# A change to a kernel

A Trainium2 kernel in Tile for eight cores. Each change is traced through the code before it is run; then its result is given, and at the end why.

## The inputs

From the reference program:

~~~python
D_MODEL = 2048
BATCH = 1
SEQ = 256
DEPTH = 2
CHUNK = 64
N_MIXERS = 2
N_A = (DEPTH + N_MIXERS - 1) // N_MIXERS
N_B = DEPTH // N_MIXERS
NORM_EPS = 1e-6
SGU_BLOCK = 128
SGU_WIDTH = 2 * D_MODEL
SGU_GROUPS = 16
SGU_GROUP_DIM = SGU_WIDTH // SGU_GROUPS
MLA_HEADS = 16
Q_LORA_RANK = 448
KV_LORA_RANK = 512
QK_NOPE_DIM = 128
QK_ROPE_DIM = 64
V_HEAD_DIM = 128
MLA_WIDTH = MLA_HEADS * V_HEAD_DIM
ROPE_THETA = 10000.0
Q_BLOCK = 128
kernel_name = "hybrid_sgu_mla_adaln_sandwich"
_drawn_inputs = setup_float32
def setup_float32(seed: int = 0) -> dict:
    key = jax.random.key(0)
    ks = jax.random.split(key, 17)
    f32 = jnp.float32
    D = D_MODEL
    def nrm(k, shape, s):
        return jax.random.normal(k, shape, f32) * s
    def gain(k, shape):
        return 1.0 + 0.05 * jax.random.normal(k, shape, f32)
    mla_in_cols = Q_LORA_RANK + KV_LORA_RANK + QK_ROPE_DIM + MLA_WIDTH
    return {
        'x': nrm(ks[0], (BATCH, SEQ, D), 1.0),
        'c': nrm(ks[1], (BATCH, D), 1.0),
        'ada_w': nrm(ks[2], (DEPTH, D, 3 * D), 0.5 * D ** -0.5),
        'ada_b': nrm(ks[3], (DEPTH, 3 * D), 0.01),
        'pre_g': gain(ks[4], (DEPTH, D)),
        'post_g': gain(ks[5], (DEPTH, D)),
        'sgu_w_in': nrm(ks[6], (N_A, D, 3 * SGU_WIDTH), D ** -0.5),
        'sgu_norm_g': gain(ks[7], (N_A, SGU_WIDTH)),
        'sgu_w_s': nrm(ks[8], (N_A, SGU_GROUPS, SGU_BLOCK, SGU_BLOCK), SGU_BLOCK ** -0.5),
        'sgu_b_s': gain(ks[9], (N_A, SGU_GROUPS, SGU_BLOCK)),
        'sgu_w_out': nrm(ks[10], (N_A, SGU_WIDTH, D), SGU_WIDTH ** -0.5),
        'mla_w_in': nrm(ks[11], (N_B, D, mla_in_cols), D ** -0.5),
        'mla_q_norm_g': gain(ks[12], (N_B, Q_LORA_RANK)),
        'mla_kv_norm_g': gain(ks[13], (N_B, KV_LORA_RANK)),
        'mla_w_uq': nrm(ks[14], (N_B, Q_LORA_RANK, MLA_HEADS * (QK_NOPE_DIM + QK_ROPE_DIM)), Q_LORA_RANK ** -0.5),
        'mla_w_ukv': nrm(ks[15], (N_B, KV_LORA_RANK, MLA_HEADS * (QK_NOPE_DIM + V_HEAD_DIM)), KV_LORA_RANK ** -0.5),
        'mla_w_out': nrm(ks[16], (N_B, MLA_WIDTH, D), MLA_WIDTH ** -0.5),
    }
def setup_float32(seed=0):
    import zlib
    import numpy as np
    out = dict(_drawn_inputs(seed))
    spreads = {}
    factors = {'ada_b': 3.098,
     'sgu_norm_g': 5.971,
     'sgu_b_s': 4.974,
     'mla_q_norm_g': 8.0,
     'mla_kv_norm_g': 3.875}
    for name, (base, spread) in spreads.items():
        noise = np.random.default_rng([zlib.crc32(name.encode()), seed]).standard_normal(out[name].shape)
        drawn = base * np.exp(spread * noise) if base else spread * noise
        out[name] = __import__('jax').numpy.asarray(drawn.astype(out[name].dtype))
    for name, factor in factors.items():
        out[name] = (out[name] * factor).astype(out[name].dtype)
    return out
def setup_inputs():
    return {k: jnp.asarray(v).astype(jnp.bfloat16) for k, v in setup_float32(0).items()}
~~~

## The kernel

This version passes the check below.

~~~python
from concourse.replica_groups import get_cc_xor_peer_info
import numpy as np
import ml_dtypes
import concourse.bass as bass
from concourse import mybir
from concourse.masks import make_identity
BF = mybir.dt.bfloat16
F32 = mybir.dt.float32
ALU = mybir.AluOpType
ACTF = mybir.ActivationFunctionType
AX = mybir.AxisListType
ALL8 = ("core_a", "core_b", "hbm")
EPS = 1e-6
SYNC = mybir.DependencyInfo(mybir.DependencyClass.Sync, mybir.DependencyReason.DATA)
GROUP = [list(range(8))]
def input_shard_spec():
    return {
        "sgu_norm_g": (None, ALL8),
        "sgu_w_s": (None, ALL8, None, None),
        "sgu_b_s": (None, ALL8, None),
        "sgu_w_out": (None, ALL8, None),
        "mla_w_uq": (None, None, ALL8),
        "mla_w_ukv": (None, None, ALL8),
        "mla_w_out": (None, None, ALL8),
    }
def rope_tables():
    inv = 10000.0 ** (-np.arange(0, 64, 2, dtype=np.float32) / 64.0)
    ang = np.arange(256, dtype=np.float32)[None, :] * inv[:, None]
    cos, sin = np.cos(ang), np.sin(ang)
    eye = np.eye(32)
    spread = [np.concatenate([eye] * 4, 1), np.concatenate([-eye, eye, -eye, eye], 1)]
    return np.concatenate([cos, sin, *spread], 1).astype(ml_dtypes.bfloat16)
def core_tables():
    t = np.zeros((128, 8, 10), np.float32)
    p = np.arange(128)
    for r in range(8):
        q = (r < 3) | ((r == 3) & (p < 64))
        k = ((r == 3) & (p >= 64)) | ((r > 3) & (r < 7)) | ((r == 7) & (p < 64))
        t[:, r, 0], t[:, r, 1] = q, k
        t[:, r, 2 + r] = np.where(q, 192.0 ** -0.5, 1.0)
    return t.reshape(128, 80)
def token_tables():
    return np.eye(128, dtype=np.float32).astype(ml_dtypes.bfloat16)
def row_tables():
    t = np.zeros((16, 131), np.float32)
    t[1::2, 0:128] = 1
    t[0::2, 128] = 1
    t[1::2, 129] = 1
    t[0, 130], t[1, 130] = 1 / 448, 1 / 512
    return t
def kernel(tc, ins, outs):
    nc = tc.nc
    ET = mybir.EngineType
    with tc.manual_schedule(engines={ET.SP, ET.Pool, ET.PE, ET.DVE, ET.Activation}):
        with tc.sbuf_pool(name="sb", bufs=1) as sb, tc.psum_pool(name="pp", bufs=8) as pp:
            body(tc, nc, ins, outs[0], sb, pp)
def body(tc, nc, ins, out, sb, pp):
    dve, act, gp, pe, sp = nc.vector, nc.scalar, nc.gpsimd, nc.tensor, nc.sync
    def ps(shape, dt=F32):
        return pp.tile(shape, dt, name="ps", tag="ps")
    def T(shape, dt, name, tag=None, bufs=None):
        return sb.tile(shape, dt, name=name, tag=tag or name, **({"bufs": bufs} if bufs else {}))
    def after(a, b):
        tc.add_manual_dep(a.ins, b.ins.name, SYNC, reason="pace loads behind exchanges")
    pm0 = T([128, 4], F32, "pm0"); mg0 = T([128, 8, 4], F32, "mg0")
    pmA = T([128, 2], F32, "pmA"); mgA = T([128, 8, 2], F32, "mgA")
    pmS = T([128, 2], F32, "pmS"); mgS = T([128, 8, 2], F32, "mgS")
    pmH = T([128, 2], F32, "pmH"); mgH = T([128, 8, 2], F32, "mgH")
    r1a = [T([128, 8, 16], F32, "r1a%d" % b) for b in range(2)]
    st = T([128, 4], F32, "st"); sta = T([128, 8, 4], F32, "sta")
    rv = [[T([128, 8, 128], BF, "rv%d%d" % (b, h)) for h in range(2)] for b in range(2)]
    h2o = [T([128, 256], BF, "h2o%d" % b) for b in range(2)]
    h2x = T([128, 9, 256], BF, "h2x")
    h2a = [h2x[:, 0:8], T([128, 8, 256], BF, "h2a1")]
    cqo = [T([128, 128], BF, "cqo%d" % b) for b in range(2)]
    cqa = [T([128, 8, 128], BF, "cqa%d" % b) for b in range(2)]
    ko = [T([2, 256], BF, "ko%d" % b) for b in range(2)]
    ka = [T([16, 256], BF, "ka%d" % b) for b in range(2)]
    oo = [[T([128, 128], BF, "oo%d%d" % (b, h)) for h in range(2)] for b in range(2)]
    oa = [[T([128, 8, 128], BF, "oa%d%d" % (b, h)) for h in range(2)] for b in range(2)]
    x1a = T([128, 4, 8, 128], BF, "x1a")
    x1h = [x1a[:, e] for e in range(4)]
    yo = [[T([128, 128], BF, "yo%d%d" % (b, e)) for e in range(2)] for b in range(2)]
    ya = [T([128, 2, 8, 128], BF, "ya%d" % b) for b in range(2)]
    yh = [[ya[b][:, e] for e in range(2)] for b in range(2)]
    so = [T([128, 2], F32, "so%d" % b) for b in range(2)]
    sa = [T([128, 8, 2], F32, "sa%d" % b) for b in range(2)]
    shared = [mg0, mgA, mgS, mgH, *r1a, sta, *rv[0], *rv[1], *h2a, *cqa, *ka, *oa[0], *oa[1], *sa]
    for t in ya:
        dve.memset(t[:], 0.0)
    cc_cm = tc.collective(replica_groups=GROUP, shared_outs=[t[:] for t in shared + ya + [x1a]], sems=len(shared) + 8)
    cc = cc_cm.__enter__()
    sem_of = {id(t): s for t, s in zip(shared + yh[0] + yh[1] + x1h, cc.sems)}
    def gather(dst, src, pattern="R p f -> S p R f", sizes=None):
        ap = dst if isinstance(dst, bass.AP) else dst[:]
        n = cc.remote_dma_broadcast_einops(ap, src, remote_sem=sem_of[id(dst)], repeat=pattern, sizes=sizes)
        cc.wait_inc(sem_of[id(dst)], n, acquire=[ap])
    def to_first(dst, src, slot=lambda ap, r: ap[:, r]):
        ap = dst if isinstance(dst, bass.AP) else dst[:]
        sem = sem_of[id(dst)]
        for arm in tc.SwitchCoreId([mybir.EngineType.Pool], n=128):
            r = arm.logical % 8
            peers = [get_cc_xor_peer_info(arm.logical ^ k, r ^ k, node_id_4=arm.node_id_4) for k in range(8)]
            me = peers[0]
            cc.remote_dma(slot(ap, r), src, remote_sem=sem, pid=me.peer_pid, routing_id=me.peer_routing_id, dma_engine_mask=me.peer_dma_mask)
            if r == 0:
                cc.wait_inc(sem, sum(p.peer_dma_mask.bit_count() for p in peers), acquire=[ap])
    def a2a(dst, src):
        n = cc.remote_dma_broadcast_einops(dst[:], src, remote_sem=sem_of[id(dst)], rearrange="R P S F -> S P R F")
        cc.wait_inc(sem_of[id(dst)], n, acquire=[dst[:]])
    xt = T([128, 2, 2048], BF, "xt", tag="xt")
    xv = ins["x"][0].rearrange("(b t) d -> t b d", b=2)
    for b in range(2):
        sp.dma_start(out=xt[:, b], in_=xv[:, b])
    ctr = T([16, 128], BF, "ctr")
    act.dma_start(out=ctr[:], in_=ins["c"].rearrange("o (j p) -> (o j) p", p=128))
    act.preload_act_table_set("gelu_and_others")
    pid = sp.partition_id()
    loads = []
    def load(out_, in_, gate=None, depth=3):
        d = sp.dma_start(out=out_, in_=in_)
        if len(loads) >= depth:
            after(d, loads[-depth])
        if gate is not None:
            after(d, gate)
        loads.append(d)
        return d
    sel = T([128, 16], BF, "sel")
    sp.dma_start(out=sel[:], in_=nc.inline_tensor(token_tables(), name="tok_tab")[:, bass.ds(pid * 16, 16)])
    ident = T([128, 128], BF, "ident")
    make_identity(nc, ident[:])
    ad_src = [ins["ada_w"][i].rearrange("(j p) (q c) -> p j q c", p=128, q=3) for i in range(2)]
    ada0 = []
    prr = T([24, 128], BF, "prr")
    for q in range(4):
        t = T([128, 4, 2, 256], BF, "ada0_%d" % q, tag="ada", bufs=6)
        for e in range(2):
            load(t[:, :, e], ad_src[0][:, 4 * q:4 * q + 4, e, bass.ds(pid * 256, 256)], depth=8)
        ada0.append(t)
    pid_p = gp.partition_id()
    for e in range(2):
        gp.dma_start(out=prr[6 * e:6 * e + 6], in_=ins["ada_b"].rearrange("l (q c) -> (l q) c", q=3)[:, bass.ds(pid_p * 256 + e * 128, 128)])
    for i, n in enumerate(("pre_g", "post_g")):
        for e in range(2):
            gp.dma_start(out=prr[12 + 4 * i + 2 * e:14 + 4 * i + 2 * e], in_=ins[n][:, bass.ds(pid_p * 256 + e * 128, 128)])
    gp.dma_start(out=prr[20:24], in_=ins["sgu_norm_g"].rearrange("l (r p) -> (l r) p", p=128))
    nhalf = T([128, 2], F32, "nhalf")
    gp.memset(nhalf[:], -0.5)
    ones = T([128, 128], BF, "ones")
    gp.memset(ones[:], 1.0)
    epc = T([128, 1], F32, "epc")
    gp.memset(epc[:], EPS)
    ctp = ps([128, 1024], BF)
    pe.transpose(ctp[:, 0:16], ctr[:], ident[0:16, 0:16])
    cond = T([128, 16], BF, "cond")
    cth = T([128, 16], F32, "cth")
    chf = T([128, 16], F32, "chf")
    act.activation(cth[:], ctp[:, 0:16], ACTF.Tanh, scale=0.5)
    dve.tensor_scalar(chf[:], ctp[:, 0:16], 0.5, None, ALU.mult)
    dve.scalar_tensor_tensor(cond[:], cth[:], 1.0, chf[:], ALU.add, ALU.mult)
    ssq = T([128, 4], F32, "ssq")
    scr = T([128, 2048], BF, "scr")
    rsx = T([128, 2], F32, "rsx")
    xn = T([128, 2, 2048], BF, "xn", tag="xn")
    def x_sq(b):
        act.activation(scr[:, 0:1024], xt[:, b, 0:1024], ACTF.Square, accum_out=ssq[:, 2 * b:2 * b + 1])
        dve.scalar_tensor_tensor(scr[:, 1024:2048], xt[:, b, 1024:2048], 1.0, xt[:, b, 1024:2048], ALU.mult, ALU.mult, accum_out=ssq[:, 2 * b + 1:2 * b + 2])
    def x_rs(b):
        dve.tensor_tensor(rsx[:, b:b + 1], ssq[:, 2 * b:2 * b + 1], ssq[:, 2 * b + 1:2 * b + 2], ALU.add)
        dve.tensor_scalar(rsx[:, b:b + 1], rsx[:, b:b + 1], 1.0 / 2048, EPS, ALU.mult, ALU.add)
        gp.tensor_tensor(rsx[:, b:b + 1], rsx[:, b:b + 1], nhalf[:, 0:1], ALU.pow)
    def x_nm(b):
        dve.tensor_scalar(xn[:, b], xt[:, b], rsx[:, b:b + 1], None, ALU.mult)
    x_sq(0); x_rs(0); x_sq(1); x_nm(0); x_rs(1); x_nm(1)
    pt = ps([128, 1024], BF)
    pa = ps([128, 4])
    warm = ps([128, 512])
    hps = [ps([128, 4, 256], BF) for _ in range(4)]
    def x_tr(b, j0, j1):
        for j in range(j0, j1):
            pe.transpose(hps[j // 4][:, j % 4, b * 128:(b + 1) * 128], xn[:, b, j * 128:(j + 1) * 128], ident[:])
    def ada_mv(q):
        for jj in range(4):
            j = 4 * q + jj
            for e in range(4):
                last = pe.matmul(pa[:, e:e + 1], lhsT=ada0[q][:, jj, e // 2, (e % 2) * 128:(e % 2) * 128 + 128], rhs=cond[:, j:j + 1], start=(j == 0 and e == 0), stop=(j == 15 and e == 3))
        return last
    xoT = T([128, 2, 16, 16], BF, "xoT")
    pxo = ps([128, 2, 16, 16])
    def x_own(b):
        for j in range(16):
            pe.matmul(pxo[:, b, j], lhsT=xt[:, b, j * 128:(j + 1) * 128], rhs=sel[:], start=True, stop=True)
    x_own(0); x_own(1)
    act.activation(xoT[:], pxo[:], ACTF.Copy)
    ada_mv(0)
    x_tr(0, 0, 16)
    ada_mv(1)
    x_tr(1, 0, 8)
    ada_mv(2)
    par = T([128, 24], F32, "par")
    pe.transpose(pt[:, 0:24], prr[:], ident[0:24, 0:24])
    dve.tensor_copy(par[:], pt[:, 0:24])
    bia = par[:, 0:12].rearrange("p (e l q) -> p l q e", e=2, l=2)
    gns = par[:, 12:20].rearrange("p (n e l) -> p n l e", n=2, e=2)
    sgn = par[:, 20:24]
    for l in range(2):
        dve.tensor_scalar(bia[:, l, 1], bia[:, l, 1], 1.0, None, ALU.add)
    mod0_ready = ada_mv(3)
    dve.tensor_tensor(pm0[:].rearrange("p (q e) -> p q e", q=2), pa[:].rearrange("p (q e) -> p q e", q=2), bia[:, 0, 0:2], ALU.add)
    dve.tensor_tensor(pm0[:, 2:4], pm0[:, 2:4], gns[:, 0, 0], ALU.mult)
    gather(mg0, pm0[:])
    x_tr(1, 8, 16)
    def keep_warm(n):
        for i in range(n):
            pe.matmul(warm[:], lhsT=ident[:], rhs=xn[:, 0, 0:512], start=(i == 0), stop=(i == n - 1))
    keep_warm(2)
    wv_src = ins["sgu_w_in"][0].rearrange("(j p) c -> p j c", p=128)
    win = [T([128, 16, 512], BF, "win%d" % i) for i in range(3)]
    def load_win(i, q, gate=None):
        load(win[i][:, 4 * q:4 * q + 4], wv_src[:, 4 * q:4 * q + 4, bass.ds(pid * 512 + i * 4096, 512)], gate)
    load_win(1, 0)
    wsr = T([128, 2, 128], BF, "wsr")
    bsb = T([128, 2, 128], BF, "bsb")
    sp.dma_start(out=wsr[:], in_=ins["sgu_w_s"][0].rearrange("g t s -> t g s"))
    sp.dma_start(out=bsb[:].rearrange("p g t -> p (g t)"), in_=ins["sgu_b_s"].rearrange("o g t -> o (g t)").broadcast_to([128, 256]))
    load_win(1, 1, mod0_ready)
    load_win(1, 2)
    load_win(1, 3)
    for q in range(4):
        load_win(0, q)
    for q in range(4):
        load_win(2, q)
    ctab = T([128, 10], F32, "ctab")
    sp.dma_start(out=ctab[:], in_=nc.inline_tensor(core_tables(), name="core_tab")[:, bass.ds(pid * 10, 10)])
    rtabs = T([32, 768], BF, "rtabs")
    sp.dma_start(out=rtabs[:], in_=nc.inline_tensor(rope_tables(), name="rope_tab")[:])
    rtab = T([16, 131], F32, "rtab")
    sp.dma_start(out=rtab[:], in_=nc.inline_tensor(row_tables(), name="row_tab")[:])
    wo = T([128, 4, 2048], BF, "wo")
    wo_src = ins["sgu_w_out"][0].rearrange("(c p) d -> p c d", p=128)
    for q in range(4):
        load(wo[:, q], wo_src[:, q])
    adr = {}
    def load_adr(n, gate=None):
        l, q = [(0, 2), (1, 0), (1, 1), (1, 2)][n]
        for e in range(2):
            adr[n, e] = T([128, 8, 256], BF, "adr%d%d" % (n, e), tag="ada", bufs=6)
            load(adr[n, e][:], ad_src[l][:, 8 * e:8 * e + 8, q, bass.ds(pid * 256, 256)], gate if e == (n == 1) else None, depth=(3, 3, 3, 5)[n])
    for n in (0, 2):
        load_adr(n)
    rtb = T([16, 130], BF, "rtb")
    pe_dup = T([128, 128], BF, "pe_dup")
    pe_swp = T([128, 128], BF, "pe_swp")
    gp.memset(pe_dup[0:64], 0.0)
    gp.memset(pe_swp[0:64], 0.0)
    for h in range(2):
        o = 64 * h
        gp.tensor_copy(pe_dup[64:128, o:o + 64], ident[64:128, 64:128])
        gp.tensor_copy(pe_swp[64:128, o:o + 32], ident[64:128, 96:128])
        gp.tensor_copy(pe_swp[64:128, o + 32:o + 64], ident[64:128, 64:96])
    qr = T([128, 2, 256], BF, "qr")
    kr = T([128, 2, 256], BF, "kr")
    gp.memset(qr[:], 0.0)
    gp.memset(kr[:], 0.0)
    for h in range(2):
        for b in range(2):
            m = 64 * (1 - h) + 32 * b
            gp.memset(qr[m:m + 1, h, 128 * b:128 * b + 64], 1.0)
            gp.memset(kr[m:m + 1, h, 128 * b + 64:128 * b + 128], -1e30)
    gcr = T([8, 128], BF, "gcr")
    gp.memset(gcr[:], 1.0)
    gq, gk = ins["mla_q_norm_g"], ins["mla_kv_norm_g"]
    gp.dma_start(out=gcr[0:3], in_=gq[:, 0:384].rearrange("o (s p) -> (o s) p", p=128))
    gp.dma_start(out=gcr[3:4, 0:64], in_=gq[:, 384:448])
    gp.dma_start(out=gcr[3:4, 64:128], in_=gk[:, 0:64])
    gp.dma_start(out=gcr[4:7], in_=gk[:, 64:448].rearrange("o (s p) -> (o s) p", p=128))
    gp.dma_start(out=gcr[7:8, 0:64], in_=gk[:, 448:512])
    hT = T([128, 16, 256], BF, "hT")
    for j in range(16):
        src = hps[j // 4][:, j % 4, :]
        r, e = j // 2, j % 2
        if j % 2 == 0:
            dve.tensor_scalar(hT[:, j], src, mg0[:, r, 2 + e:3 + e], mg0[:, r, e:e + 1], ALU.mult, ALU.add)
        else:
            act.activation(hT[:, j], src, ACTF.Identity, bias=mg0[:, r, e:e + 1], scale=mg0[:, r, 2 + e:3 + e])
    vps = [ps([128, 512]) for b in range(2)]
    for j in range(16):
        for b in range(2):
            pe.matmul(vps[b][:], lhsT=hT[:, j, b * 128:(b + 1) * 128], rhs=win[1][:, j], start=(j == 0), stop=(j == 15))
    vg = T([128, 2, 512], BF, "vg")
    scv = T([128, 512], BF, "scv")
    for b in range(2):
        act.activation(vg[:, b], vps[b][:], ACTF.Gelu, accum_out=st[:, 2 * b:2 * b + 1])
        dve.scalar_tensor_tensor(scv[:], vg[:, b], 1.0, vg[:, b], ALU.mult, ALU.mult, accum_out=st[:, 2 * b + 1:2 * b + 2])
    gather(sta, st[:])
    wsT = T([128, 2, 128], BF, "wsT")
    def spatial_weights():
        pt = ps([128, 1024], BF)
        for g in range(2):
            pe.transpose(pt[:, g * 128:g * 128 + 128], wsr[:, g], ident[:])
        dve.tensor_copy(wsT[:].rearrange("p g t -> p (g t)"), pt[:, 0:256])
        for g in range(2):
            gp.memset(wsT[64:128, g, 0:64], 0.0)
    ug = T([128, 4, 256], BF, "ug")
    pu = [ps([128, 2, 256]) for _ in range(2)]
    for j in range(16):
        if j == 8:
            spatial_weights()
        for c in range(4):
            pe.matmul(pu[c // 2][:, c % 2], lhsT=win[0][:, j, c * 128:(c + 1) * 128], rhs=hT[:, j], start=(j == 0 and c % 2 == 0), stop=(j == 15 and c % 2 == 1))
    for k in range(2):
        act.activation(ug[:, 2 * k:2 * k + 2], pu[k][:], ACTF.Gelu)
    gsel = T([128, 1], F32, "gsel")
    gsc = T([128, 8], F32, "gsc")
    msk = T([128, 2], BF, "msk")
    lst = T([128, 4], F32, "lst")
    mu2 = T([128, 2], F32, "mu2")
    lr = T([128, 2], F32, "lr")
    lv = lst[:].rearrange("p (b q) -> p b q", q=2)
    dve.tensor_reduce(lst[:], sta[:].rearrange("p s c -> p c s"), AX.X, ALU.add)
    dve.tensor_scalar(lst[:], lst[:], 1.0 / 4096, None, ALU.mult)
    dve.tensor_tensor(mu2[:], lv[:, :, 0], lv[:, :, 0], ALU.mult)
    dve.tensor_tensor(mu2[:], lv[:, :, 1], mu2[:], ALU.subtract)
    dve.tensor_scalar(lr[:], mu2[:], EPS, None, ALU.add)
    gp.tensor_tensor(lr[:], lr[:], nhalf[:], ALU.pow)
    vn = T([128, 2, 512], BF, "vn")
    for b in range(2):
        dve.tensor_scalar(vn[:, b], vg[:, b], lst[:, 2 * b:2 * b + 1], lr[:, b:b + 1], ALU.subtract, ALU.mult)
    def bl(b):
        return slice(128 * b, 128 * b + 128)
    uvm = T([128, 4, 256], BF, "uvm")
    vm = T([128, 4, 128], F32, "vm")
    yT = T([128, 4, 256], BF, "yT")
    zth = T([128, 2, 128], F32, "zth")
    zs = T([128, 2, 128], BF, "zs")
    def z_pair(b, c0):
        p = ps([128, 2, 128])
        for c in range(2):
            for j in range(16):
                pe.matmul(p[:, c], lhsT=win[2][:, j, (c0 + c) * 128:(c0 + c + 1) * 128], rhs=hT[:, j, bl(b)], start=(j == 0), stop=(j == 15))
        return p
    def z_gate(p, b, c0):
        act.activation(zth[:], p[:], ACTF.Tanh, scale=0.5)
        dve.scalar_tensor_tensor(zs[:], zth[:], 1.0, p[:], ALU.add, ALU.mult)
        dve.tensor_tensor(yT[:, c0:c0 + 2, bl(b)], zs[:], uvm[:, c0:c0 + 2, bl(b)], ALU.mult)
    def spatial_mm(b):
        p2 = ps([128, 4, 128])
        for c2 in range(4):
            pe.matmul(p2[:, c2], lhsT=vn[:, b, c2 * 128:(c2 + 1) * 128], rhs=wsT[:, c2 // 2], start=True, stop=True)
        return p2
    def spatial_out(p2, b):
        for c2 in range(4):
            dve.scalar_tensor_tensor(vm[:, c2], p2[:, c2], sgn[:, c2:c2 + 1], bsb[:, c2 // 2], ALU.mult, ALU.add)
        dve.scalar_tensor_tensor(uvm[:, :, bl(b)], ug[:, :, bl(b)], 0.5, vm[:], ALU.mult, ALU.mult)
    ypst = T([128, 2, 8, 16, 16], BF, "ypst", tag="xt")
    def out_mm(p, dt, b, d):
        for c in range(4):
            pe.matmul(p[:, dt], lhsT=wo[:, c, d * 128:(d + 1) * 128], rhs=yT[:, c, bl(b)], start=(c == 0), stop=(c == 3))
    def out_cp(b, d, n, p, eng):
        dst = ypst[:, b, :, d:d + n]
        src = p[:].rearrange("p d (r i) -> p r d i", r=8)
        return dve.tensor_copy(dst, src) if eng == 0 else act.activation(dst, src, ACTF.Copy)
    def out_send(b, h):
        a2a(rv[b][h], ypst[:, b, :, 8 * h:8 * h + 8].rearrange("p r d i -> p r (d i)"))
    def out_q(b, q, eng, split=False):
        n = 2 if split else 4
        for k in range(4 // n):
            p = ps([128, n, 128])
            for dt in range(n):
                out_mm(p, dt, b, 4 * q + n * k + dt)
            r = out_cp(b, 4 * q + n * k, n, p, (eng + k) % 2)
        if q % 2 == 1:
            out_send(b, q // 2)
        return r
    def ada_cols(acc, c0, n, st_, sp_):
        for j in range(16):
            for e in range(2):
                pe.matmul(acc[:, c0 + e:c0 + e + 1], lhsT=adr[n, j // 8][:, j % 8, e * 128:e * 128 + 128], rhs=cond[:, j:j + 1], start=(j == 0 and e == 0 and st_), stop=(j == 15 and e == 1 and sp_))
    host2 = T([128, 8192], BF, "host2", tag="win2")
    sp0 = spatial_mm(0)
    sp1 = spatial_mm(1)
    spatial_out(sp0, 0)
    zp = z_pair(0, 0)
    z_gate(zp, 0, 0)
    zp = z_pair(0, 2)
    z_gate(zp, 0, 2)
    spatial_out(sp1, 1)
    pgc = ps([128, 1024], BF)
    pe.transpose(pgc[:, 0:8], gcr[:], ident[0:8, 0:8])
    zp = z_pair(1, 0)
    z_gate(zp, 1, 0)
    dve.tensor_tensor(gsc[:], pgc[:, 0:8], ctab[:, 2:10], ALU.mult)
    dve.tensor_reduce(gsel[:], gsc[:], AX.X, ALU.add)
    dve.tensor_copy(msk[:], ctab[:, 0:2])
    dve.tensor_copy(rtb[:], rtab[:, 0:130])
    for q in range(4):
        out_q(0, q, q % 2)
    zp = z_pair(1, 2)
    z_gate(zp, 1, 2)
    act.preload_act_table_set("natural_log_exp_and_others")
    prod = [host2[:, 1024 * b:1024 * b + 1024].rearrange("p (j n t) -> p j n t", j=16, n=4) for b in range(2)]
    for b in range(2):
        act.activation(prod[b][:, :, 3], xoT[:, b], ACTF.Square)
    pgA = ps([128, 2])
    ada_cols(pgA, 0, 0, True, True)
    dve.tensor_tensor(pmA[:], pgA[:], bia[:, 0, 2], ALU.add)
    load_adr(1, dve.tensor_tensor(pmA[:], pmA[:], gns[:, 1, 0], ALU.mult))
    gather(mgA, pmA[:])
    gp0 = mgA[:].rearrange("p r e -> p (r e)")
    yg = T([128, 2, 16, 16], BF, "yg")
    x1 = T([128, 16, 32], BF, "x1")
    xA = T([128, 2, 16, 16], BF, "xA")
    r0 = T([128, 2, 16], F32, "r0"); r0b = T([128, 2, 16], BF, "r0b")
    r1 = T([128, 2, 16], F32, "r1")
    s1 = T([128, 2, 16], F32, "s1")
    yps, sumps = {}, {}
    def bc_d(v, n=16):
        return v.unsqueeze(1).broadcast_to([128, n, 16])
    def nrm_sum(b, h):
        yps[b, h] = ps([128, 8, 16])
        for s in range(8):
            pe.matmul(yps[b, h][:].rearrange("p d t -> p (d t)"), lhsT=ident[:], rhs=rv[b][h][:, s], start=(s == 0), stop=(s == 7))
    def nrm_yg(b, h):
        js = slice(8 * h, 8 * h + 8)
        dve.tensor_tensor(yg[:, b, js], yps[b, h][:], gp0[:, js].unsqueeze(2).broadcast_to([128, 8, 16]), ALU.mult)
        act.activation(prod[b][:, js, 0], yps[b, h][:], ACTF.Square)
    def nrm_prod(b, h):
        nrm_yg(b, h)
        nrm_pr(b, h)
    def nrm_pr(b, h):
        js = slice(8 * h, 8 * h + 8)
        dve.tensor_tensor(prod[b][:, js, 1], yg[:, b, js], xoT[:, b, js], ALU.mult)
        act.activation(prod[b][:, js, 2], yg[:, b, js], ACTF.Square)
    def nrm_red(b):
        sumps[b] = ps([128, 4, 16])
        for j in range(16):
            pe.matmul(sumps[b][:], lhsT=ones[:], rhs=prod[b][:, j], start=(j == 0), stop=(j == 15))
    def nrm_r0(b):
        sm_ = sumps[b]
        act.activation(r0[:, b], sm_[:, 0], ACTF.Ln, bias=epc[:], scale=1.0 / 2048)
        act.activation(r0b[:, b], r0[:, b], ACTF.Exp, scale=-0.5)
        act.activation(r0[:, b], r0[:, b], ACTF.Exp, scale=-0.5)
    def nrm_s1(b, fill=()):
        sm_ = sumps[b]
        fill = list(fill)
        def step():
            if fill:
                fill.pop(0)()
        dve.tensor_tensor(s1[:, b], sm_[:, 2], r0[:, b], ALU.mult)
        step()
        dve.scalar_tensor_tensor(s1[:, b], sm_[:, 1], 2.0, s1[:, b], ALU.mult, ALU.add)
        step()
        dve.tensor_tensor(s1[:, b], s1[:, b], r0[:, b], ALU.mult)
        step()
        dve.tensor_tensor(s1[:, b], s1[:, b], sm_[:, 3], ALU.add)
        step()
        dve.tensor_scalar(s1[:, b], s1[:, b], 0.0, None, ALU.max)
        while fill:
            step()
    def nrm_r1(b):
        act.activation(r1[:, b], s1[:, b], ACTF.Ln, bias=epc[:], scale=1.0 / 2048)
        act.activation(r1[:, b], r1[:, b], ACTF.Exp, scale=-0.5)
        gather(r1a[b], r1[:, b])
    def nrm_x1(b):
        x1v = x1[:, :, 16 * b:16 * b + 16]
        dve.tensor_tensor(xA[:, b], yg[:, b], bc_d(r0b[:, b]), ALU.mult)
        dve.tensor_tensor(x1v, xA[:, b], xoT[:, b], ALU.add)
    scb = T([128, 16, 16], BF, "scb")
    xs = T([128, 16, 16], BF, "xs")
    ys = T([128, 16, 16], BF, "ys")
    gp.memset(h2x[:, 8], 0.0)
    def sc_bcast():
        return mgS[:].unsqueeze(3).broadcast_to([128, 8, 2, 16])
    def by_e(v):
        return v.rearrange("p (r e) i -> p r e i", e=2)
    def x1s_send(b):
        o = h2o[b][:].rearrange("p (d i) -> p d i", i=16)
        if b == 0:
            r = dve.tensor_tensor(by_e(o), by_e(x1[:, :, 0:16]), sc_bcast(), ALU.mult)
        else:
            dve.tensor_tensor(ys[:], ys[:], bc_d(r0b[:, b]), ALU.mult)
            r = dve.tensor_tensor(o, ys[:], xs[:], ALU.add)
        gather(h2a[b], h2o[b][:])
        return r
    def b1_bcast():
        act.activation(by_e(scb[:]), sc_bcast(), ACTF.Copy)
    def b1_scaled_dve():
        return (lambda: dve.tensor_tensor(xs[:], xoT[:, 1], scb[:], ALU.mult),
                lambda: dve.tensor_tensor(ys[:], yg[:, 1], scb[:], ALU.mult))
    halves = {}
    def mod_half_mm(i):
        n = (2, 1)[i - 1]
        halves[i] = ps([128, 2])
        ada_cols(halves[i], 0, n, True, True)
    def mod_half_out(i):
        pm, mg, n = ((pmS, mgS, 2), (pmH, mgH, 1))[i - 1]
        r = dve.tensor_tensor(pm[:], halves[i][:], bia[:, 1, n - 1], ALU.add)
        if n == 2:
            r = dve.tensor_tensor(pm[:], pm[:], gns[:, 0, 1], ALU.mult)
        gather(mg, pm[:])
        return r
    wm_src = ins["mla_w_in"][0].rearrange("(j p) c -> p j c", p=128)
    host0 = T([128, 8192], BF, "host0", tag="win0")
    host1 = T([128, 8192], BF, "host1", tag="win1")
    wc = host0[:, 0:2048].rearrange("p (j c) -> p j c", j=16)
    uq = host0[:, 2048:3584].rearrange("p (s c) -> p s c", s=4)
    ukv = host0[:, 3584:6144].rearrange("p (s c) -> p s c", s=5)
    wz = host1[:, 0:4096].rearrange("p (j c) -> p j c", j=16)
    wout = host1[:, 4096:8192].rearrange("p (j c) -> p j c", j=16)
    rope = host0[:, 6144:6656].rearrange("p (j c) -> p j c", j=2)
    uqs, uks = ins["mla_w_uq"][0], ins["mla_w_ukv"][0]
    wout_src = ins["mla_w_out"][0].rearrange("(j p) c -> p j c", p=128)
    def load_wc(q, gate=None):
        load(wc[:, 4 * q:4 * q + 4], wm_src[:, 4 * q:4 * q + 4, bass.ds(pid * 128, 128)], gate, depth=3)
    def load_wz(q, gate=None):
        load(wz[:, 4 * q:4 * q + 4], wm_src[:, 4 * q:4 * q + 4, bass.ds(pid * 256 + 1024, 256)], gate, depth=3)
    gp.memset(uq[64:128, 3], 0.0)
    gp.memset(ukv[0:64, 0], 0.0)
    gp.memset(ukv[64:128, 4], 0.0)
    nrm_sum(0, 0)
    nrm_prod(0, 0)
    out_q(1, 0, 1)
    out_q(1, 1, 0)
    nrm_sum(0, 1)
    nrm_prod(0, 1)
    out_q(1, 2, 1)
    out_q(1, 3, 1, True)
    for q in range(3):
        load_wc(q)
    mod_half_mm(1)
    load_wc(3, mod_half_out(1))
    load(uq[:, 0:3], uqs[0:384].rearrange("(s p) c -> p s c", p=128), depth=5)
    nrm_red(0)
    nrm_r0(0)
    nrm_sum(1, 0)
    keep_warm(1)
    nrm_sum(1, 1)
    nrm_x1(0)
    b1_bcast()
    mod_half_mm(2)
    keep_warm(1)
    gates = []
    nrm_s1(0, [lambda: nrm_yg(1, 0), lambda: gates.append(x1s_send(0)), lambda: nrm_pr(1, 0), lambda: nrm_yg(1, 1), lambda: nrm_pr(1, 1)])
    load(ukv[64:128, 0], uks[0:64], gates[0], depth=5)
    load(ukv[0:64, 4], uks[448:512], depth=5)
    load(uq[0:64, 3], uqs[384:448], depth=5)
    load(ukv[:, 1], uks[64:192], depth=5)
    mod_half_out(2)
    nrm_r1(0)
    xs_, ys_ = b1_scaled_dve()
    xs_()
    ys_()
    nrm_red(1)
    keep_warm(2)
    prope = ps([128, 2, 256])
    for k in range(2):
        pe.matmul(prope[:, k], lhsT=rtabs[:, 512 + 128 * k:640 + 128 * k], rhs=rtabs[:, 256 * k:256 * k + 256], start=True, stop=True)
    nrm_r0(1)
    act.activation(rope, prope[:], ACTF.Copy)
    gate = x1s_send(1)
    dve.tensor_copy(h2x[:, 8].rearrange("p (r e i) -> p r e i", e=2, i=16)[:, :, :, 0], mgH[:])
    load(ukv[:, 2:4], uks[192:448].rearrange("(s p) c -> p s c", p=128), gate, depth=5)
    wqr = host2[:, 2048:2560].rearrange("p (s h c) -> p s h c", s=4, h=2)
    wqs = host2[:, 2560:3072].rearrange("p (s h c) -> p s h c", s=4, h=2)
    uqv = uq.rearrange("p s (h c) -> p s h c", h=2)
    sqo = T([128, 2, 128], BF, "sqo")
    def h2s(j):
        return h2x[:].rearrange("p r (d i) -> p d r i", i=16)[:, j]
    def h2v(b, j):
        return h2a[b][:].rearrange("p r (d i) -> p d r i", i=16)[:, j]
    cc_ = T([128, 4], F32, "cc_")
    cin = T([128, 2, 128], F32, "cin")
    def shift_c():
        p = ps([128, 1])
        for j in range(16):
            pe.matmul(p[:], lhsT=wc[:, j], rhs=h2x[:, 8, 16 * j:16 * j + 1], start=(j == 0), stop=(j == 15))
        return (lambda: dve.tensor_copy(cc_[:, 2:3], p[:]),
                lambda: dve.tensor_tensor(cc_[:, 3:4], cc_[:, 2:3], gsel[:], ALU.mult))
    def r1row(b):
        return r1a[b][:].rearrange("p r i -> p (r i)")
    def mla_in(b):
        p = ps([128, 128])
        for j in range(16):
            pe.matmul(p[:], lhsT=wc[:, j], rhs=h2v(b, j), start=(j == 0), stop=(j == 15))
        return p
    def mla_cin(b, p):
        dve.tensor_tensor(cin[:, b], p[:], r1row(b), ALU.mult)
    def mla_c(b):
        r = act.activation(cqo[b][:], cin[:, b], ACTF.Identity, bias=cc_[:, 3:4], scale=gsel[:])
        act.activation(sqo[:, b], cin[:, b], ACTF.Square, bias=cc_[:, 2:3])
        gather(cqa[b], cqo[b][:])
        return r
    def mla_ssq(b):
        pkr = ps([2, 128])
        pe.matmul(pkr[:], lhsT=msk[:], rhs=sqo[:, b], start=True, stop=True)
        dve.tensor_scalar(ko[b][:, 0:128], pkr[:], rtab[0:2, 130:131], None, ALU.mult)
        r = dve.scalar_tensor_tensor(ko[b][:, 128:256], pkr[:], rtab[0:2, 130:131], ko[b][:, 0:128], ALU.mult, ALU.subtract)
        gather(ka[b], ko[b][:], "R p f -> S (R p) f")
        return r
    x1o = T([128, 512], BF, "x1o", tag="scr")
    def x1_rows():
        pt = ps([128, 512], BF)
        for j in range(16):
            g = j // 4
            pe.transpose(pt[32 * g:32 * g + 32, (j % 4) * 128:(j % 4 + 1) * 128], x1[:, j], ident[:])
        return pt
    def x1_send(e):
        gather(x1h[e], x1o[:, 128 * e:128 * e + 128], "R (q i) f -> S (R i) q f", dict(q=8))
    QK, KV = range(4), range(5)
    qn = host0[:, 6656:7168].rearrange("p (h t) -> p h t", h=2)
    kn = host0[:, 7168:7680].rearrange("p (h t) -> p h t", h=2)
    vv = host0[:, 7680:8192].rearrange("p (k c) -> p k c", k=2)
    tq = T([128, 2, 4, 128], BF, "tq")
    rk = T([128, 2, 130], F32, "rk")
    def rt(b, w):
        return rk[:, b, 128 + w:129 + w]
    def k_up(b):
        c = cqa[b]
        pk_ = ps([128, 2, 128])
        for i, w in enumerate((pe_dup, pe_swp)):
            pe.matmul(pk_[:, i], lhsT=w[:], rhs=c[:, 7], start=True, stop=True)
        pkn = ps([128, 2, 128])
        for h in range(2):
            for s in KV:
                pe.matmul(pkn[:, h], lhsT=ukv[:, s, h * 256:h * 256 + 128], rhs=c[:, s + 3], start=(s == 0), stop=(s == 4))
        return pk_, pkn
    def k_rope(b, pk_):
        dve.tensor_tensor(tq[:, b, 2:4], pk_[:], rope[:, :, bl(b)], ALU.mult)
        for h in range(2):
            hs = slice(64 * h, 64 * h + 64)
            dve.tensor_tensor(kr[hs, h, bl(b)], tq[hs, b, 2], tq[hs, b, 3], ALU.add)
    def k_rk(b, pkn):
        prk = ps([128, 130])
        for k in range(2):
            pe.matmul(prk[:, 0:128], lhsT=rtb[:, 0:128], rhs=ka[b][:, 128 * k:128 * k + 128], start=(k == 0), stop=(k == 1))
        for k in range(2):
            pe.matmul(prk[:, 128:130], lhsT=ka[b][:, 128 * k:128 * k + 128], rhs=rtb[:, 128:130], start=(k == 0), stop=(k == 1))
        act.activation(rk[:, b], prk[:], ACTF.Ln, bias=epc[:])
        act.activation(rk[:, b], rk[:, b], ACTF.Exp, scale=-0.5)
    def k_n(b, pkn):
        dve.tensor_tensor(kn[:, :, bl(b)], pkn[:], rk[:, b, 0:128].unsqueeze(1).broadcast_to([128, 2, 128]), ALU.mult)
    def q_up(b):
        c = cqa[b]
        pr_ = ps([128, 2, 128])
        for i, w in enumerate((wqr, wqs)):
            for s in QK:
                pe.matmul(pr_[:, i], lhsT=w[:, s].rearrange("p h c -> p (h c)"), rhs=c[:, s], start=(s == 0), stop=(s == 3))
        pq = ps([128, 2, 128])
        for h in range(2):
            for s in QK:
                pe.matmul(pq[:, h], lhsT=uq[:, s, h * 192:h * 192 + 128], rhs=c[:, s], start=(s == 0), stop=(s == 3))
        dve.tensor_tensor(tq[:, b, 0:2], pr_[:], rope[:, :, bl(b)], ALU.mult)
        for h in range(2):
            hs = slice(64 * h, 64 * h + 64)
            dve.tensor_tensor(qr[hs, h, bl(b)], tq[hs, b, 0], tq[hs, b, 1], ALU.add)
        act.activation(qn[:, :, bl(b)], pq[:], ACTF.Copy)
    def v_mm(b):
        c = cqa[b]
        pv = ps([128, 256])
        for s in KV:
            pe.matmul(pv[:], lhsT=c[:, s + 3], rhs=ukv[:, s].rearrange("p (h e c) -> p h e c", h=2, e=2)[:, :, 1], start=(s == 0), stop=(s == 4))
        return pv
    def v_cp(b, pv):
        act.activation(vv[:, b], pv[:], ACTF.Copy, scale=rt(b, 1))
    mx = T([128, 4], F32, "mx"); sm = T([128, 4], F32, "sm")
    sz = T([128, 2, 2, 128], BF, "sz")
    mth = T([128, 2, 2, 128], F32, "mth", tag="vm")
    scp, pzs, pts, pos = {}, {}, {}, {}
    def i_of(b, h):
        return 2 * b + h
    def pr_of(b, h):
        return host2[:, 4608 + 256 * i_of(b, h):4608 + 256 * i_of(b, h) + 128 * (b + 1)]
    def prT_of(b, h):
        return host2[:, 5632 + 256 * i_of(b, h):5632 + 256 * i_of(b, h) + 128 * (b + 1)]
    def score(b, h):
        nk = 128 * (b + 1)
        p = ps([128, 256])
        pe.matmul(p[:, 0:nk], lhsT=qn[:, h, bl(b)], rhs=kn[:, h, 0:nk], start=True, stop=False)
        pe.matmul(p[:, 0:nk], lhsT=qr[:, h, bl(b)], rhs=kr[:, h, 0:nk], start=False, stop=True)
        scp[b, h] = p
    def soft_exp(b, h):
        i, nk = i_of(b, h), 128 * (b + 1)
        dve.tensor_reduce(mx[:, i:i + 1], scp[b, h][:, 0:nk], AX.X, ALU.max, negate=True)
        dve.tensor_tensor(mx[:, i:i + 1], mx[:, i:i + 1], rt(b, 0), ALU.mult)
        act.activation(pr_of(b, h), scp[b, h][:, 0:nk], ACTF.Exp, bias=mx[:, i:i + 1], scale=rt(b, 0), accum_out=sm[:, i:i + 1])
    def soft_nrm(b, h):
        i = i_of(b, h)
        soft_rcp(b, h)
        soft_mul(b, h)
    def soft_rcp(b, h):
        i = i_of(b, h)
        dve.reciprocal(sm[:, i:i + 1], sm[:, i:i + 1])
    def soft_mul(b, h):
        i = i_of(b, h)
        dve.tensor_scalar(pr_of(b, h), pr_of(b, h), sm[:, i:i + 1], None, ALU.mult)
    def p_tr(b, h):
        pt = ps([128, 1024], BF)
        for kb in range(b + 1):
            pe.transpose(pt[:, 128 * kb:128 * kb + 128], pr_of(b, h)[:, kb * 128:(kb + 1) * 128], ident[:])
        return lambda: dve.tensor_copy(prT_of(b, h), pt[:, 0:128 * (b + 1)])
    def pv_mm(b, h):
        po = ps([128, 128])
        for kb in range(b + 1):
            pe.matmul(po[:], lhsT=vv[:, kb, h * 128:(h + 1) * 128], rhs=prT_of(b, h)[:, 128 * kb:128 * kb + 128], start=(kb == 0), stop=(kb == b))
        pos[b, h] = po
    def o_out(b, h):
        dve.tensor_tensor(oo[b][h][:], pos[b, h][:], sz[:, b, h], ALU.mult)
        gather(oa[b][h], oo[b][h][:])
    def z_up(b, c):
        pzs[b, c] = ps([128, 128 if b else 144])
        for j in range(16):
            pe.matmul(pzs[b, c][:], lhsT=wz[:, j, c * 128:(c + 1) * 128], rhs=h2v(b, j) if b else h2s(j), start=(j == 0), stop=(j == 15))
    zc = T([128, 2, 2, 128], F32, "zc", tag="vn")
    def z_t(b, c):
        dve.tensor_tensor(zc[:, b, c], pzs[b, c][:, 0:128], r1row(b), ALU.mult)
        if b == 0:
            dve.tensor_copy(cc_[:, c:c + 1], pzs[b, c][:, 128:129])
    def z_s(b, c):
        dve.tensor_scalar(zc[:, b, c], zc[:, b, c], cc_[:, c:c + 1], -40.0, ALU.add, ALU.max)
    def z_sig(b, c):
        act.activation(mth[:, b, c], zc[:, b, c], ACTF.Exp, scale=-1.0)
        act.activation(mth[:, b, c], mth[:, b, c], ACTF.Ln, bias=1.0)
        act.activation(mth[:, b, c], mth[:, b, c], ACTF.Exp, scale=-1.0)
    def z_mul(b, c):
        dve.tensor_tensor(sz[:, b, c], zc[:, b, c], mth[:, b, c], ALU.mult)
    yps2 = {}
    sqy = T([128, 512], BF, "sqy", tag="scv")
    gpb = T([128, 256], F32, "gpb")
    def o_proj(b, h):
        if h == 0:
            yps2[b] = [ps([128, 128]) for _ in range(2)]
        for e in range(2):
            for r in range(8):
                pe.matmul(yps2[b][e][:], lhsT=oa[b][h][:, r], rhs=wout[:, 2 * r + h, 128 * e:128 * e + 128], start=(h == 0 and r == 0), stop=(h == 1 and r == 7))
    def y_out(b, fill=None):
        for e in range(2):
            es = slice(128 * e, 128 * e + 128)
            if e == 1 and fill:
                fill()
            def scale():
                dve.tensor_tensor(yo[b][e][:], yps2[b][e][:], gpb[:, es], ALU.mult)
            def square():
                act.activation(sqy[:, 0:128], yps2[b][e][:], ACTF.Square, accum_out=so[b][:, e:e + 1])
            for op in (scale, square) if e == 0 else (square, scale):
                op()
        to_first(yh[b][0], yo[b][0][:])
        gather(sa[b], so[b][:])
        to_first(yh[b][1], yo[b][1][:])
    rf = T([128, 2], F32, "rf")
    fo = T([128, 2, 2048], BF, "fo", tag="xn")
    def final_rf(b):
        dve.tensor_reduce(rf[:, b:b + 1], sa[b][:].rearrange("p r o -> p (r o)"), AX.X, ALU.add)
        act.activation(rf[:, b:b + 1], rf[:, b:b + 1], ACTF.Ln, bias=epc[:], scale=1.0 / 2048)
        act.activation(rf[:, b:b + 1], rf[:, b:b + 1], ACTF.Exp, scale=-0.5)
    def final_scale(b, q):
        dve.tensor_scalar(fo[:, b, 512 * q:512 * q + 512].rearrange("p (r e c) -> p r e c", r=2, e=2), ya[b][:, :, 2 * q:2 * q + 2].rearrange("p e r c -> p r e c"), rf[:, b:b + 1], None, ALU.mult)
    def final(b):
        def v(t):
            return t.rearrange("p (r e c) -> p r e c", r=2, e=2)
        def w(t):
            return t.rearrange("p (h c) -> p h c", h=4)
        dst = [fo[:, b, 512 * q:512 * q + 512] for q in range(4)]
        res = [x1a[:, :, 2 * q + b] for q in range(4)]
        srcs = [ya[b][:, :, 2 * q:2 * q + 2].rearrange("p e r c -> p r e c") for q in range(4)]
        def scale(q):
            act.activation(v(dst[q]), srcs[q], ACTF.Copy, scale=rf[:, b:b + 1])
        def add(q, eng=dve):
            eng.tensor_tensor(w(dst[q]), w(dst[q]), res[q], ALU.add)
        def store(q, eng):
            eng.dma_start(out=out[0, b * 128:(b + 1) * 128, 512 * q:512 * q + 512], in_=dst[q])
        scale(1)
        scale(3)
        if b == 0:
            add(0)
            store(0, sp)
            final_scale(0, 2)
            final_rf(1)
            add(2)
            store(2, sp)
            add(3)
            add(1, gp)
            store(3, sp)
            store(1, sp)
        else:
            final_scale(1, 0)
            final_scale(1, 2)
            add(0)
            store(0, sp)
            add(2)
            store(2, act)
            add(3)
            add(1, gp)
            store(3, sp)
            store(1, act)
    p0 = mla_in(0)
    sc_ = shift_c()
    keep_warm(3)
    nrm_s1(1, [lambda: None, lambda: None, lambda: mla_cin(0, p0), *sc_])
    nrm_r1(1)
    gate = mla_c(0)
    load_wz(0, gate)
    nrm_x1(1)
    dve.tensor_copy(wqr, uqv[:, :, :, 128:192])
    dve.tensor_copy(wqs[:, :, :, 0:32], uqv[:, :, :, 160:192])
    dve.tensor_copy(wqs[:, :, :, 32:64], uqv[:, :, :, 128:160])
    p1 = mla_in(1)
    px1 = x1_rows()
    mla_cin(1, p1)
    gate = mla_c(1)
    act.activation(x1o[:], px1[:], ACTF.Copy)
    mla_ssq(0)
    pk0, pkn = k_up(0)
    mla_ssq(1)
    k_rope(0, pk0)
    for q in range(1, 4):
        load_wz(q, gate if q == 1 else None)
    for q in range(4):
        load(wout[:, 4 * q:4 * q + 4], wout_src[:, 4 * q:4 * q + 4], depth=5)
    load_adr(3)
    q_up(0)
    k_rk(0, pkn)
    k_n(0, pkn)
    pk1, pkn1 = k_up(1)
    k_rope(1, pk1)
    v_cp(0, v_mm(0))
    k_rk(1, pkn1)
    q_up(1)
    k_n(1, pkn1)
    score(0, 0); score(0, 1)
    v1 = v_mm(1)
    soft_exp(0, 0); soft_exp(0, 1)
    score(1, 0); score(1, 1)
    soft_exp(1, 0); soft_exp(1, 1)
    v_cp(1, v1)
    hold = T([128, 2], F32, "hold")
    gp.tensor_copy(hold[:], wout[:, 12, 0:2])
    for e in range(3):
        x1_send(e)
    z_up(0, 0); z_up(0, 1)
    soft_nrm(0, 0); soft_nrm(0, 1)
    soft_nrm(1, 0)
    z_t(0, 0)
    soft_rcp(1, 1)
    z_s(0, 0)
    z_sig(0, 0)
    soft_mul(1, 1)
    c0, c1 = p_tr(0, 0), p_tr(0, 1)
    z_t(0, 1)
    c0()
    z_s(0, 1)
    z_sig(0, 1)
    c1()
    z_up(1, 0)
    pv_mm(0, 0); pv_mm(0, 1)
    z_mul(0, 0)
    z_t(1, 0)
    o_out(0, 0)
    z_s(1, 0)
    z_sig(1, 0)
    z_mul(0, 1)
    o_out(0, 1)
    x1_send(3)
    z_up(1, 1)
    z_t(1, 1)
    c0, c1 = p_tr(1, 0), p_tr(1, 1)
    c0()
    z_s(1, 1)
    z_sig(1, 1)
    c1()
    pg = ps([128, 2])
    ada_cols(pg, 0, 3, True, True)
    gpo = T([128, 2], F32, "gpo")
    gd = T([128, 2, 128], BF, "gd")
    pv_mm(1, 0); pv_mm(1, 1)
    z_mul(1, 0)
    dve.tensor_tensor(gpo[:], pg[:], bia[:, 1, 2], ALU.add)
    o_out(1, 0)
    dve.tensor_tensor(gpo[:], gpo[:], gns[:, 1, 1], ALU.mult)
    dve.tensor_scalar(gd[:, 0], ident[:], gpo[:, 0:1], None, ALU.mult)
    z_mul(1, 1)
    dve.tensor_scalar(gd[:, 1], ident[:], gpo[:, 1:2], None, ALU.mult)
    o_out(1, 1)
    o_proj(0, 0)
    p = ps([128, 256])
    for q in range(2):
        pe.matmul(p[:, q * 128:(q + 1) * 128], lhsT=ones[:], rhs=gd[:, q], start=True, stop=True)
    dve.tensor_copy(gpb[:], p[:])
    o_proj(0, 1)
    y_out(0)
    o_proj(1, 0); o_proj(1, 1)
    final_rf(0)
    y_out(1, lambda: final_scale(0, 0))
    final(0)
    final(1)
    cc_cm.__exit__(None, None, None)
~~~

## The check

Each version is built for the chip and then run in the instruction-level simulator with its race detector on. The run must end, and the outputs must be finite and agree with the reference within bounds. A version can fail by a data race, a semaphore race, a deadlock, NaN or inf, wrong values, a read of memory that it has not written, or a refusal by the build. The simulator fills memory that was never written with NaN and refuses most reads of bytes that still belong to an earlier tile. Tile gives a tile its slot at its first write; tiles of one tag take their slots in the order in which the code first writes them, while other ready work may be reordered; a deadlock over slots is found when the kernel is built.

## Change 1, to the kernel above

~~~diff
--- before.py
+++ after.py
@@ -86,11 +86,10 @@
     so = [T([128, 2], F32, "so%d" % b) for b in range(2)]
     sa = [T([128, 8, 2], F32, "sa%d" % b) for b in range(2)]
     shared = [mg0, mgA, mgS, mgH, *r1a, sta, *rv[0], *rv[1], *h2a, *cqa, *ka, *oa[0], *oa[1], *sa]
-    for t in ya:
-        dve.memset(t[:], 0.0)
-    cc_cm = tc.collective(replica_groups=GROUP, shared_outs=[t[:] for t in shared + ya + [x1a]], sems=len(shared) + 8)
+    cc_cm = tc.collective(replica_groups=GROUP, shared_outs=[t[:] for t in shared + ya + [x1a]], sems=len(shared) + 16)
     cc = cc_cm.__enter__()
     sem_of = {id(t): s for t, s in zip(shared + yh[0] + yh[1] + x1h, cc.sems)}
+    sent_of = {id(t): s for t, s in zip(yh[0] + yh[1] + x1h, cc.sems[len(shared) + 8:])}
     def gather(dst, src, pattern="R p f -> S p R f", sizes=None):
         ap = dst if isinstance(dst, bass.AP) else dst[:]
         n = cc.remote_dma_broadcast_einops(ap, src, remote_sem=sem_of[id(dst)], repeat=pattern, sizes=sizes)
@@ -102,7 +101,8 @@
             r = arm.logical % 8
             peers = [get_cc_xor_peer_info(arm.logical ^ k, r ^ k, node_id_4=arm.node_id_4) for k in range(8)]
             me = peers[0]
-            cc.remote_dma(slot(ap, r), src, remote_sem=sem, pid=me.peer_pid, routing_id=me.peer_routing_id, dma_engine_mask=me.peer_dma_mask)
+            cc.remote_dma(slot(ap, r), src, remote_sem=sem, pid=me.peer_pid, routing_id=me.peer_routing_id, dma_engine_mask=me.peer_dma_mask, local_sem=sent_of[id(dst)])
+            cc.wait_inc(sent_of[id(dst)], me.peer_dma_mask.bit_count(), acquire_for_writing=[src])
             if r == 0:
                 cc.wait_inc(sem, sum(p.peer_dma_mask.bit_count() for p in peers), acquire=[ap])
     def a2a(dst, src):
@@ -317,6 +317,8 @@
     mu2 = T([128, 2], F32, "mu2")
     lr = T([128, 2], F32, "lr")
     lv = lst[:].rearrange("p (b q) -> p b q", q=2)
+    for t in ya:
+        dve.memset(t[:], 0.0)
     dve.tensor_reduce(lst[:], sta[:].rearrange("p s c -> p c s"), AX.X, ALU.add)
     dve.tensor_scalar(lst[:], lst[:], 1.0 / 4096, None, ALU.mult)
     dve.tensor_tensor(mu2[:], lv[:, :, 0], lv[:, :, 0], ALU.mult)
~~~

### Trace

1. The diff, in order.
- Entry: the two `dve.memset(t[:], 0.0)` over `ya` leave the place before `cc_cm.__enter__()`; `sems` goes from `len(shared) + 8` to `len(shared) + 16`.
- `sent_of` maps the ids of `yh[0] + yh[1] + x1h` to `cc.sems[len(shared) + 8:]`.
- `to_first`: `cc.remote_dma` gains `local_sem`, and each arm gains a `wait_inc` on it with `acquire_for_writing=[src]`.
- The memsets return before `dve.tensor_reduce(lst[:], sta...)`. No shape, pool tag or PSUM bank changes.

2. Semaphore indices. `shared` holds 4 (`mg0, mgA, mgS, mgH`) + 2 `r1a` + 1 `sta` + 4 `rv` + 2 `h2a` + 2 `cqa` + 2 `ka` + 4 `oa` + 2 `sa` = 23. `sem_of` zips 23 + 2 + 2 + 4 = 31 names with indices 0..30. `sent_of` takes 31..38, eight names for eight semaphores. No index is shared. The total of 39 is small against the 256 per core that the Trainium skill gives on its architecture page. The `x1h` entries stay unused because `x1_send` calls `gather`.

3. Key lookup. `y_out` passes `yh[b][0]` and `yh[b][1]`, the same stored objects whose ids were taken, so all four calls find distinct entries: 31, 32 for b=0 and 33, 34 for b=1. Each is waited on once per core.

4. Can the local wait go unmet? An arm sends one DMA with `dma_engine_mask=me.peer_dma_mask` and waits for `me.peer_dma_mask.bit_count()`. The receiver's total is `sum(p.peer_dma_mask.bit_count() for p in peers)`, so the remote side counts one per masked engine per sender. The new count uses the same unit for one sender. The body that posts `local_sem` is not printed; nothing printed gives it another unit.

5. Can the Pool waits form a cycle? On core 5, `to_first(yh[0][0])` sends, waits for its own send, then goes to `gather(sa[0])`. Core 0 sends, waits for its own send, then waits for eight contributions to `yh[0][0]`. Every other core posts its contribution before any wait of its own in that call. The second call, `yh[0][1]`, and both calls for b=1 repeat this. The local wait depends only on a DMA issued just before it, so no cycle appears.

6. `acquire_for_writing=[src]`: the source is `yo[b][e][:]`, written by one `scale` in `y_out` and sent once. There are four separate tiles and no later writer, so this acquire blocks no subsequent work.

7. Who fills `ya` on cores 1..7? Only core 0 receives. All cores execute `final_scale` and the ACT `scale(q)` on `ya`. The moved memset still covers all of `ya[0]` and `ya[1]`, 2048 bf16 elements per partition each, and precedes those reads in the code. DVE may write bf16 SBUF. Uninitialised bytes are therefore not read.

8. The moved write now lies after the collective opens. Could a peer's data land in core 0's `ya` first and be zeroed? A peer reaches `to_first(yh[0][0])` after `o_proj(0, 0)` and `o_proj(0, 1)`, which read every slot of `oa[0][0]` and `oa[0][1]`. Core 0's slot comes from its `o_out(0, h)`, a DVE write to `oo[0][h]` far behind the memset on the same engine.

9. Issue order alone would not prove completion. The skill's PSUM page calls VectorE's queue strict FIFO, and its VectorE page says the next op does not start until the pipe drains, while warning that this is no data-visibility fence. The stronger chain is through completion: `gather(oa[0][h], ...)` on core 0 must wait for the DVE completion of `o_out`, whose DVE semaphore count comes after the memsets' counts. That passes to the peer through the remote semaphore, then PE, DVE and Pool there. For b=1 the path through `oa[1][h]` is later still. Premature remote landing is closed off.

10. On core 0 itself, `wait_inc(sem, ..., acquire=[ap])` follows the memset in the trace, and final reads follow that acquire. An unwritten `ya` at entry matches how `mg0` or `x1a` is handed over: none has a local write before `__enter__`. The neighbours at the new location use `sta` and `lst`, which are disjoint from `ya`.

11. Forecast: a pass. The riskiest access is the DVE memset of a shared buffer after entry; `gather(oa[b][h], oo[b][h][:])` orders it before every peer's send. The residual doubt is the unprinted accounting of `local_sem` and the collective's treatment of a local write.

Verdict before the run: it passes the check (chance of passing: 74 in 100).

### Result

The version passed the check.

## Why change 1 passed

A near version failed with a data race:

~~~text
concourse.bass_interp.WorkerRaceCondition: Worker process crashed during simulation: 1 (exit code 1)
Worker 1 raised bass_rust.RaceCondition: Multi-core race on ya0_143: prior op issued by core 0, current op issued by core 0 (detected on core 0)
WRITE(ya0_143) without proper synchronization with prior op WRITE(ya0_143) which is core 0 Pool instruction #51, but this WRITE is only synchronized with core 0 Pool instructions through #50.
Prior Instruction I-1185 :  PL Memset wait:S[Pool_88]>=33 out=[dt.bfloat16@ya0_143_set:[[2048, 128], [1, 2048]]] mode=Const constant=0  update:S[Pool_88]++1 layer=timed_kernel
[cut]
~~~

From that version to this one:

~~~diff
--- before.py
+++ after.py
@@ -318,4 +318,6 @@
     lr = T([128, 2], F32, "lr")
     lv = lst[:].rearrange("p (b q) -> p b q", q=2)
+    for t in ya:
+        dve.memset(t[:], 0.0)
     dve.tensor_reduce(lst[:], sta[:].rearrange("p s c -> p c s"), AX.X, ALU.add)
     dve.tensor_scalar(lst[:], lst[:], 1.0 / 4096, None, ALU.mult)
@@ -579,6 +581,4 @@
     def r1row(b):
         return r1a[b][:].rearrange("p r i -> p (r i)")
-    for t in ya:
-        gp.memset(t[:], 0.0)
     def mla_in(b):
         p = ps([128, 128])
~~~

It could most easily have broken where core 0's own `cc.remote_dma(slot(ap, r), src, ...)` writes into its own `ya`: once the memset sits after `cc_cm.__enter__()`, that send needs an order behind it. The send's source keeps it. `yo[b][e]` is written by `dve.tensor_tensor(yo[b][e][:], yps2[b][e][:], gpb[:, es], ALU.mult)`. The send must wait for that DVE result, whose count on DVE lies after `dve.memset(t[:], 0.0)`. Peers' sends follow through `gather(oa[b][h], oo[b][h][:])`, whose source is also a DVE write.

In the near version `gp.memset(t[:], 0.0)` ran on Pool, and lower down, after the last Pool result that DVE reads before the send. The DVE result behind the send then says nothing about it. The message reports a core 0 write to `ya0_143` ordered "only" through Pool #50, with the Pool Memset being #51. The current operation is cut off, but the message calls it a write issued by core 0, and core 0's own send is the only printed core 0 write to `ya` after the memset.

Rule, from the message: issue order on Pool does not cover the memset's completion; a wait on that completion or on one counted after it, or an explicit drain, must. The skill's GPSIMD page agrees that completion gates only what waits on the instruction's semaphore.

The earlier kernel's memsets stood before `cc_cm.__enter__()`; how that entry orders them is not printed.

On a chip. No chip run of this version is shown, and a pass in the simulator leaves that open.

The trace in hindsight. Step 9 decided it for the peers: a DVE completion count after the memsets carries the order to their sends.

Step 5 is false: "Core 0 sends, waits for its own send, then waits for eight contributions". By default `cc.wait_inc` only declares the count and holds no engine. Its conclusion, no cycle, stands. Steps 3 and 4 speak of the same wait: the local count is announced, once per core; nothing writes `yo` later, and the end of the kernel waits for it.

Steps 8 and 9 order only the peers' sends. Step 10 speaks of core 0's reads after the acquire, so core 0's own send, the racing write of the near version, was left without its closing line, the DVE write of `yo`.

Step 4 rested on the unprinted body that posts `local_sem`. The pass settles, in the simulator, that count and the local write after entry. The counts 23, 31, indices 31 to 38 and total 39 recount correctly.

To carry over. When the initialising write of a remote-DMA destination moves past the collective's entry, check that every send into it, the core's own included, is ordered by a wait on a completion counted at or after that write on the engine that did it, or by an explicit drain of that engine; an earlier completion, such as Pool #50 here, is not enough. Issue order on the queue that starts the send does not give this.
